# A change to a kernel

A Trainium2 kernel in Tile. Each change is traced through the code before it is run; then its result is given, and at the end why.

## The inputs

From the reference program:

~~~python
D_MODEL = 1024
BATCH = 1
SEQ = 1024
DEPTH = 1
DEC_BATCH = 8
DEC_SEQ = 1
PAST_LEN = 4096
PAGE_SIZE = 128
POOL_WINDOWS = (2, 4, 8, 16)
POOL_GROUPS = len(POOL_WINDOWS)
POOL_GROUP_WIDTH = 128
POOL_WIDTH = POOL_GROUPS * POOL_GROUP_WIDTH
POOL_BUF = max(POOL_WINDOWS) - 1
N_HEADS = 8
N_KV_HEADS = 2
HEAD_DIM = 64
GROUP = N_HEADS // N_KV_HEADS
Q_WIDTH = N_HEADS * HEAD_DIM
KV_WIDTH = N_KV_HEADS * HEAD_DIM
WINDOW = 128
BLOCK = WINDOW
D_FF = ((8 * D_MODEL + 3 * 256 - 1) // (3 * 256)) * 256
IN_WIDTH = POOL_WIDTH + Q_WIDTH + 2 * KV_WIDTH + 2 * D_MODEL
EPS = 1e-6
NEG = -1e30
kernel_name = "gated_pool_swa_hybrid_step"
_drawn_inputs = setup_inputs
def setup_inputs(seed: int = 0) -> dict:
    key = jax.random.key(seed)
    ks = jax.random.split(key, 20)
    w_buf = min(WINDOW, PAST_LEN)
    f32 = jnp.float32
    def nrm(k, shape, scale):
        return jax.random.normal(k, shape, f32) * scale
    return {
        "x_prompt": nrm(ks[0], (BATCH, SEQ, D_MODEL), 1.0),
        "x_sample": nrm(ks[1], (DEC_BATCH, DEC_SEQ, D_MODEL), 1.0),
        "cache_k": nrm(ks[2], (DEPTH, DEC_BATCH, w_buf, N_KV_HEADS, HEAD_DIM), 1.0),
        "cache_v": nrm(ks[3], (DEPTH, DEC_BATCH, w_buf, N_KV_HEADS, HEAD_DIM), 1.0),
        "state_pool": nrm(ks[4], (DEPTH, DEC_BATCH, POOL_BUF, POOL_WIDTH), 1.0),
        "norm1": 1.0 + nrm(ks[5], (DEPTH, D_MODEL), 0.05),
        "w_in": nrm(ks[6], (DEPTH, D_MODEL, IN_WIDTH), D_MODEL ** -0.5),
        "q_norm": 1.0 + nrm(ks[7], (DEPTH, HEAD_DIM), 0.05),
        "k_norm": 1.0 + nrm(ks[8], (DEPTH, HEAD_DIM), 0.05),
        "sinks": nrm(ks[9], (DEPTH, N_HEADS), 0.5),
        "pool_mix_w": nrm(ks[10], (DEPTH, POOL_GROUPS, POOL_GROUP_WIDTH, POOL_GROUP_WIDTH), POOL_GROUP_WIDTH ** -0.5),
        "pool_scale": 1.0 + nrm(ks[11], (DEPTH, POOL_WIDTH), 0.1),
        "w_pool_proj": nrm(ks[12], (DEPTH, POOL_WIDTH, D_MODEL), POOL_WIDTH ** -0.5),
        "w_attn_proj": nrm(ks[13], (DEPTH, Q_WIDTH, D_MODEL), Q_WIDTH ** -0.5),
        "w_out": nrm(ks[14], (DEPTH, D_MODEL, D_MODEL), D_MODEL ** -0.5),
        "norm2": 1.0 + nrm(ks[15], (DEPTH, D_MODEL), 0.05),
        "w_gate": nrm(ks[16], (DEPTH, D_MODEL, D_FF), D_MODEL ** -0.5),
        "w_up": nrm(ks[17], (DEPTH, D_MODEL, D_FF), D_MODEL ** -0.5),
        "w_down": nrm(ks[18], (DEPTH, D_FF, D_MODEL), D_FF ** -0.5),
    }
def setup_inputs(seed=0):
    import zlib
    import numpy as np
    out = dict(_drawn_inputs(seed))
    spreads = {}
    factors = {'q_norm': 8.0, 'sinks': 31.828}
    for name, (base, spread) in spreads.items():
        noise = np.random.default_rng([zlib.crc32(name.encode()), seed]).standard_normal(out[name].shape)
        drawn = base * np.exp(spread * noise) if base else spread * noise
        out[name] = __import__('jax').numpy.asarray(drawn.astype(out[name].dtype))
    for name, factor in factors.items():
        out[name] = (out[name] * factor).astype(out[name].dtype)
    return out
~~~

## The kernel

This version passes the check below. Parts that the changes do not touch are left out, as marked.

~~~python
from contextlib import ExitStack
import concourse.bass as bass
import concourse.tile as tile
from concourse import mybir
from concourse.masks import make_identity
F32 = mybir.dt.float32
F32R = mybir.dt.float32r
I32 = mybir.dt.int32
AF = mybir.ActivationFunctionType
ALU = mybir.AluOpType
AX = mybir.AxisListType
PSUM = bass.MemoryType.PSUM
DRAM = bass.MemoryType.DRAM
P = 128
NS = 8
SEQ = 1024
NT = NS + SEQ
KD = 8
D_FF = 2816
NF = D_FF // P
NEG = -1e30
EPS = 1e-6
CH = ((0, 264), (264, 384), (648, 384))
CB = ((0, 1), (2, 3, 4), (5, 6, 7))
_TC = dict(schedule_with_timeline_sim=True)
GROUPS = ((0, 6), (6, 12), (12, 18), (18, 22))
def hybrid_step(tc, x_prompt, x_sample, cache_k, cache_v, state_pool, norm1, w_in, q_norm, k_norm, sinks,
# ... lines 28 to 31 left out
    V, A, G, T, SP = nc.vector, nc.scalar, nc.gpsimd, nc.tensor, nc.sync
    def pool(name, bufs=1, side="left", **kw):
        es = ExitStack()
        p = es.enter_context(tc.tile_pool(name=name, bufs=bufs, side=side, reuse_waits="tile", **kw))
        return p, es
    def psum_pool(name, bufs):
        es = ExitStack()
        p = es.enter_context(tc.tile_pool(name=name, bufs=bufs, space=PSUM, reuse_waits="tile"))
        return p, es
    const, const_es = pool("const")
    wp, wp_es = pool("wp")
    tmp, tmp_es = pool("tmp", bufs=4)
    scr, scr_es = pool("scr", space=DRAM)
    def t512(name):
        return tmp.tile([P, 512], F32, tag="t512", name=name)
    warm = const.tile([P, 1], F32, name="warm")
    V.memset(warm, 1.0)
    A.activation(warm, warm, AF.Square)
    ident = const.tile([P, P], F32, name="ident")
    make_identity(nc, ident)
    ones = const.tile([P, P], F32, name="ones")
    G.memset(ones, 1.0)
    bones = const.tile([P, P], F32, name="bones")
# ... lines 55 to 57 left out
    mask = const.tile([P, 256], F32, name="mask")
    G.memset(mask, 0.0)
    G.affine_select(out=mask, in_=mask, pattern=[[1, 256]], base=0, channel_multiplier=-1,
                    compare_op=ALU.is_ge, fill=NEG)
    G.affine_select(out=mask, in_=mask, pattern=[[-1, 256]], base=128, channel_multiplier=1,
                    compare_op=ALU.is_ge, fill=NEG)
    mask0 = const.tile([P, 256], F32, name="mask0")
    G.tensor_copy(mask0, mask)
    G.memset(mask0[:, 0:128], NEG)
    icnt = const.tile([P, 16], F32, name="icnt")
    for i in range(16):
        G.memset(icnt[:, i:i + 1], 1.0 / (i + 1))
    bm64 = const.tile([64, 8], F32, name="bm64")
    G.memset(bm64, 1.0)
    G.affine_select(out=bm64, in_=bm64, pattern=[[-8, 8]], base=0, channel_multiplier=1,
                    compare_op=ALU.is_ge, fill=0.0)
    G.affine_select(out=bm64, in_=bm64, pattern=[[8, 8]], base=7, channel_multiplier=-1,
                    compare_op=ALU.is_ge, fill=0.0)
    sinkb = const.tile([P, 8], F32, name="sinkb")
    knb = const.tile([P, 64], F32, name="knb")
    sink64 = const.tile([64, 1], F32, name="sink64")
    def late_vectors():
        SP.dma_start(sinkb, sinks.broadcast_to([P, 8]))
        SP.dma_start(knb, k_norm.broadcast_to([P, 64]))
        for b in range(8):
            SP.dma_start(sink64[8 * b:8 * b + 8, :], sinks.rearrange("o h -> h o"))
    cols = const.tile([P, 22], F32, name="cols")
# ... lines 85 to 87 left out
    knc = cols[:, 21:22]
    qn8 = const.tile([P, 1], F32, name="qn8")
    rq = const.tile([P, 8, 2, 4], F32, name="rq")
    ssq = const.tile([P, 8, 2, 4], F32, name="ssq")
    qks = const.tile([P, 5, NS], F32, name="qks")
    vst = const.tile([NS, P], F32, name="vst")
    def rsqrt(y, v, n, parts, e):
        a = const.tile([P, 40], F32, tag="rs_a", bufs=2, name="rs_a")[:parts, :n]
        e.tensor_scalar(y.bitcast(I32), v.bitcast(I32), -0.5, 1597463007.0, op0=ALU.mult, op1=ALU.add)
        for _ in range(3):
# ... lines 98 to 105 left out
    def rstd_of(ss, n, inv, name, parts=P, e=G):
        v = const.tile([P, 40], F32, tag="rs_v", bufs=2, name="rs_v")[:parts, :n]
        y = const.tile([P, 40], F32, tag="rs_y", bufs=3, name=name)[:parts, :n]
        V.tensor_scalar(v, ss, inv, EPS, op0=ALU.mult, op1=ALU.add)
        rsqrt(y, v, n, parts, e)
        return y
    def wsplit(raw, nk, e=V, p=None, bufs=5):
        hi = (p or wp).tile([P, 4, P], F32R, tag="whi", bufs=bufs, name="whi")[:, :nk]
        lo = (p or wp).tile([P, 4, P], F32R, tag="wlo", bufs=bufs, name="wlo")[:, :nk]
        A.copy(hi, raw)
        e.tensor_sub(lo, raw, hi.bitcast(F32))
        return hi, lo
    def wraw(nk=4):
        return wp.tile([P, 4, P], F32, tag="wraw", bufs=3, name="wraw")[:, :nk]
    def wload(view, k0, k1, c0, e=V):
        us = []
        for k in range(k0, k1, 4):
            n = min(4, k1 - k)
            raw = wraw(n)
            SP.dma_start(raw, view[:, k:k + n, c0:c0 + P])
            us.append((n,) + wsplit(raw, n, e))
        return [(hi[:, i], lo[:, i]) for n, hi, lo in us for i in range(n)]
    def wload_q(j, e=V, p=None, bufs=5):
        us = []
        for k in range(0, 8, 4):
            raw = wraw()
            for half in range(2):
                c0 = 512 + 64 * (j + 4 * half)
                SP.dma_start(raw[:, :, 64 * half:64 * half + 64], win_v[:, k:k + 4, c0:c0 + 64])
            us.append(wsplit(raw, 4, e, p, bufs))
        return [(hi[:, i], lo[:, i]) for hi, lo in us for i in range(4)]
    def wload_attn(c0):
        raw = wraw()
        for half in range(2):
            SP.dma_start(raw[64 * half:64 * half + 64], wap_v[half][:, :, c0:c0 + P])
        hi, lo = wsplit(raw, 4)
        return [(hi[:, i], lo[:, i]) for i in range(4)]
    def mm(ps, ws, rhs):
        n = len(ws)
        for k, (wh, wl) in enumerate(ws):
# ... lines 146 to 148 left out
            T.matmul(ps, lhsT=wl, rhs=xh, start=False, stop=(k == n - 1))
    def split(hi, lo, src, e=V):
        A.copy(hi, src)
        e.tensor_sub(lo, src, hi.bitcast(F32))
    win_v = w_in[0].rearrange("(k p) c -> p k c", p=P)
# ... lines 154 to 159 left out
    xscr = scr.tile([P, KD, NT], F32, name="xscr")
# ... lines 161 to 164 left out
    pend = []
    def defer(fn, n=1):
        pend.append([n, fn])
    def tick():
        for e in list(pend):
            e[0] -= 1
            if e[0] <= 0:
                pend.remove(e)
                e[1]()
    def flush():
        while pend:
            tick()
    u1, u1_es = pool("u1", bufs=28)
    def unit(p, name, dt=F32):
        return p.tile([P, NT], dt, tag="u", name=name)
    ps1, ps1_es = psum_pool("ps1", 8)
    def bank(name):
        return ps1.tile([P, 512], F32, tag="ps", name=name)
    hTh = [unit(u1, f"hTh{k}", F32R) for k in range(KD)]
    hTl = [unit(u1, f"hTl{k}", F32R) for k in range(KD)]
    QTh, QTl = [], []
    bcp, bcp_es = pool("bcp", side="right")
    bc1 = unit(bcp, "bc1")
    t0p, t0p_es = pool("t0p", side="right")
    kvp, kvp_es = pool("kv", side="right")
    Kh = kvp.tile([P, P + SEQ], F32R, name="Kh")
    Kl = kvp.tile([P, P + SEQ], F32R, name="Kl")
    Vh = kvp.tile([P, 8, 192], F32R, name="Vh")
    Vl = kvp.tile([P, 8, 192], F32R, name="Vl")
    st, st_es = pool("st", side="right")
    def vectors(r0, r1):
        rows = t512("rows")
        srcs = [(norm1, 0, 8), (norm2, 8, 8), (pool_scale, 16, 4)]
        for src, r, n in srcs:
            if r0 <= r < r1:
                SP.dma_start(rows[r - r0:r - r0 + n, :P], src.rearrange("o (r c) -> (o r) c", c=P))
        for half in range(2):
            for src, r in ((q_norm, 20), (k_norm, 21)):
                if r0 <= r < r1:
                    SP.dma_start(rows[r - r0:r - r0 + 1, half * 64:half * 64 + 64], src)
        pc = bank("pc")
        T.transpose(pc[:, :r1 - r0], rows[:r1 - r0, :P], ident[:r1 - r0, :r1 - r0])
        V.tensor_copy(cols[:, r0:r1], pc[:, :r1 - r0])
    def vectors2():
        vectors(8, 22)
        V.tensor_scalar(qn8, cols[:, 20:21], 0.125, None, op0=ALU.mult)
        for t in (Kh, Kl):
            G.memset(t[:, 0:P].bitcast(F32), 0.0)
        for t in (Vh, Vl):
            G.memset(t[:, :, 64:128].bitcast(F32), 0.0)
    def norm_load(c):
        tiles = []
        if c == 0:
            xt = st.tile([NS, 1024], F32, name="xs")
            SP.dma_start(xt, x_sample[:, 0])
            tiles.append((NS, 0, xt))
        for i, b in enumerate(CB[c]):
            xt = unit(u1, "xr")
            for q in range(2):
                SP.dma_start(xt[:, 512 * q:512 * q + 512], x_prompt[0, b * P:(b + 1) * P, 512 * q:512 * q + 512])
            tiles.append((P, (NS if c == 0 else 0) + P * i, xt))
        return tiles
    def norm_stats(c, tiles):
        nt = len(tiles)
        ss = const.tile([P, 4], F32, tag="ss", bufs=2, name="ss")
        if c == 0:
            V.memset(ss, 1.0)
        for i, (n, off, xt) in enumerate(tiles):
            junk = unit(u1, "junk")
            if i % 2:
                A.activation(junk[:n, :1024], xt[:n, :1024], AF.Square, accum_out=ss[:n, i:i + 1])
            else:
                V.tensor_tensor_reduce(junk[:n, :1024], xt[:n, :1024], xt[:n, :1024], op0=ALU.mult, op1=ALU.add,
                                       scale=1.0, scalar=0.0, accum_out=ss[:n, i:i + 1])
        return rstd_of(ss[:, :nt], nt, 1.0 / 1024, "rstd1")
    def norm_turn(c, tiles):
        c0, N = CH[c]
        for k in range(KD):
            pt = bank("pt")
            for n, off, xt in tiles:
                T.transpose(pt[:, off:off + n], xt[:n, k * P:(k + 1) * P], ident[:n, :n])
            hi, lo = hTh[k][:, c0:c0 + N], hTl[k][:, c0:c0 + N]
            A.activation(hi, pt[:, :N], AF.Copy, scale=g1[k])
            V.scalar_tensor_tensor(lo, pt[:, :N], g1[k], hi.bitcast(F32), ALU.mult, ALU.subtract)
            xT = st.tile([P, 384], F32, tag="xT", bufs=8, name="xT")[:, :N]
            A.copy(xT, pt[:, :N])
            SP.dma_start(xscr[:, k, c0:c0 + N], xT)
    def norm_bc(c, tiles, rstd):
        c0, N = CH[c]
        pb = bank("pb")
        for i, (n, off, xt) in enumerate(tiles):
            dg = t512("dg")
            V.tensor_scalar(dg[:n, :n], ident[:n, :n], rstd[:n, i:i + 1], None, op0=ALU.mult)
            T.matmul(pb[:, off:off + n], lhsT=ones[:n, :], rhs=dg[:n, :n], start=True, stop=True)
        A.copy(bc1[:, c0:c0 + N], pb[:, :N])
    def bc_of(c):
        return bc1[:, CH[c][0]:CH[c][0] + CH[c][1]]
    def rhs_of(hi, lo, c):
        c0, N = CH[c]
        return lambda k: (hi[k][:, c0:c0 + N], lo[k][:, c0:c0 + N])
    def group(ws, hi, lo, c, ps):
        ps = ps[:, :CH[c][1]]
        mm(ps, ws, rhs_of(hi, lo, c))
        return ps
    def do_k(ws, c):
        N, nb, o = CH[c][1], len(CB[c]), (NS if c == 0 else 0)
        b0 = CB[c][0]
        ps = group(ws, hTh, hTl, c, bank("pk"))
        def rest():
# ... lines 274 to 277 left out
            def token_major():
# ... lines 279 to 283 left out
                ss = const.tile([P, 8], F32, tag="kss", bufs=2, name="kss")[:, :2 * nb]
# ... lines 285 to 295 left out
                def back():
                    pt2 = bank("pk2")[:, :nb * P]
                    for i in range(nb):
                        T.transpose(pt2[:, i * P:(i + 1) * P], kt[:, i * P:(i + 1) * P], ident)
                    sl = slice(P + b0 * P, P + (b0 + nb) * P)
                    A.activation(Kh[:, sl], pt2, AF.Copy, scale=knc)
                    V.scalar_tensor_tensor(Kl[:, sl], pt2, knc, Kh[:, sl].bitcast(F32), ALU.mult, ALU.subtract)
                defer(back, 3)
            tick()
            defer(token_major)
        return rest
    def do_v(ws, c):
        N, nb, o = CH[c][1], len(CB[c]), (NS if c == 0 else 0)
        b0 = CB[c][0]
        ps = group(ws, hTh, hTl, c, bank("pv"))
        def rest():
            vr = t512("vr")[:, :N]
            V.tensor_mul(vr, ps, bc_of(c))
            def token_major():
                pt = bank("pvt")
                for i in range(nb):
                    T.transpose(pt[:, i * P:(i + 1) * P], vr[:, o + i * P:o + (i + 1) * P], ident)
                if c == 0:
                    T.transpose(pt[:NS, 384:512], vr[:, :NS], ident)
                pv = pt[:, :nb * P].rearrange("p (b c) -> p b c", c=P)
                for kv in range(2):
                    A.copy(Vh[:, b0:b0 + nb, 128 * kv:128 * kv + 64], pv[:, :, 64 * kv:64 * kv + 64])
                for kv in range(2):
                    dst = slice(128 * kv, 128 * kv + 64)
                    V.tensor_sub(Vl[:, b0:b0 + nb, dst], pv[:, :, 64 * kv:64 * kv + 64],
                                 Vh[:, b0:b0 + nb, dst].bitcast(F32))
                if c == 0:
                    V.tensor_copy(vst, pt[:NS, 384:512])
                    SP.dma_start(new_v_sample[0, :, 127].rearrange("b h d -> b (h d)"), vst)
                if CB[c][-1] == 7:
                    nv = t512("nv")[:, :P]
                    V.tensor_copy(nv, pt[:, (nb - 1) * P:nb * P])
                    SP.dma_start(new_v_prompt[0, 0].rearrange("t h d -> t (h d)"), nv)
            tick()
            defer(token_major)
        return rest
    def do_q(ws, c, j, bank):
        c0, N = CH[c]
        nb, o, b0 = len(CB[c]), (NS if c == 0 else 0), CB[c][0]
        if c == 0:
            QTh.append(unit(u1, f"QTh{j}", F32R))
            QTl.append(unit(u1, f"QTl{j}", F32R))
        ps = group(ws, hTh, hTl, c, bank("pq"))
        def rest():
            qr = t512("qr")[:, :N]
            V.tensor_mul(qr, ps, bc_of(c))
            hi = QTh[j][:, c0:c0 + N]
            A.activation(hi, qr, AF.Copy, scale=qn8)
            sq = t512("qsq")[:, :N]
            A.activation(sq, qr, AF.Square)
            V.scalar_tensor_tensor(QTl[j][:, c0:c0 + N], qr, qn8, hi.bitcast(F32), ALU.mult, ALU.subtract)
            if c == 0:
                V.tensor_copy(qks[:, j], qr[:, :NS])
            def stats():
                pt = bank("pqt")[:, :nb * P]
                for i in range(nb):
                    T.transpose(pt[:, i * P:(i + 1) * P], sq[:, o + i * P:o + (i + 1) * P], ident)
                V.reduce_sum(ssq[:, b0:b0 + nb, :, j], pt.rearrange("p (b g d) -> p b g d", g=2, d=64), axis=AX.X)
                if j == 3:
                    r = rstd_of(ssq[:, b0:b0 + nb].rearrange("p b g j -> p (b g j)"), nb * 8, 1.0 / 64, "rstdq")
                    V.tensor_copy(rq[:, b0:b0 + nb].rearrange("p b g j -> p (b g j)"), r)
            tick()
            defer(stats)
        return rest
    vectors(0, 8)
    tl = [norm_load(0)]
    wk = wload(win_v, 0, 8, 1024, G)
    tl.append(norm_load(1))
    wv = wload(win_v, 0, 8, 1152, G)
    norm_turn(0, tl[0])
    rs = [norm_stats(0, tl[0])]
    rk = do_k(wk, 0)
    norm_turn(1, tl[1])
    vectors2()
    wq = wload_q(0, G, st, 2)
    tl.append(norm_load(2))
    norm_bc(0, tl[0], rs[0])
    rk()
    rs.append(norm_stats(1, tl[1]))
    do_v(wv, 0)()
    do_q(wq, 0, 0, bank)()
    late_vectors()
    rk = do_k(wk, 1)
    norm_turn(2, tl[2])
    norm_bc(1, tl[1], rs[1])
    rk()
    rs.append(norm_stats(2, tl[2]))
    do_v(wv, 1)()
    do_q(wq, 1, 0, bank)()
    rk = do_k(wk, 2)
    norm_bc(2, tl[2], rs[2])
    rk()
    do_v(wv, 2)()
    do_q(wq, 2, 0, bank)()
    for j in range(1, 3):
        wq = wload_q(j)
        for c in range(3):
            do_q(wq, c, j, bank)()
    flush()
    st_es.close()
    ps1_es.close()
    at, at_es = pool("at", bufs=2, side="right")
    ps2, ps2_es = psum_pool("ps2", 1)
    u = [unit(u1, f"uu{g}") for g in range(4)]
    def ptile(tag, name):
        return ps2.tile([P, 512], F32, tag=tag, bufs=2, name=name)
    tm = [unit(t0p, "t0")]
    class Att:
        pass
    def att_scores(b, kv):
        q0 = NS + P * b
        d0 = 64 * kv
        mk = mask if b else mask0
        a = Att()
        a.pr = pr = at.tile([P, 4, 256], F32, tag="p", bufs=3, name="pr")
        mx = at.tile([P, 4], F32, tag="mx", bufs=3, name="mx")
        nm = at.tile([P, 4], F32, tag="nm", bufs=3, name="nm")
        dn = at.tile([P, 4], F32, tag="dn", bufs=3, name="dn")
        es = at.tile([P, 4], F32, tag="es", bufs=3, name="es")
        kh = Kh[d0:d0 + 64, P * b:P * b + 256]
        kl = Kl[d0:d0 + 64, P * b:P * b + 256]
        for jp in range(2):
            s = ptile("s", "s")
            for jj in range(2):
                j = 2 * jp + jj
                sv = s[:, 256 * jj:256 * jj + 256]
                qh = QTh[j][d0:d0 + 64, q0:q0 + P]
                ql = QTl[j][d0:d0 + 64, q0:q0 + P]
                T.matmul(sv, lhsT=qh, rhs=kh, start=True, stop=False)
                T.matmul(sv, lhsT=qh, rhs=kl, start=False, stop=False)
                T.matmul(sv, lhsT=ql, rhs=kh, start=False, stop=True)
                V.tensor_tensor_reduce(pr[:, j], sv, mk, op0=ALU.add, op1=ALU.max,
                                       scale=rq[:, b, kv, j:j + 1], scalar=sinkb[:, 4 * kv + j:4 * kv + j + 1],
                                       accum_out=mx[:, j:j + 1])
        V.tensor_scalar(nm, mx, -1.0, None, op0=ALU.mult)
        V.tensor_sub(es, sinkb[:, 4 * kv:4 * kv + 4], mx)
        for j in range(4):
            A.activation(pr[:, j], pr[:, j], AF.Exp, bias=nm[:, j:j + 1], accum_out=dn[:, j:j + 1])
        A.activation(es, es, AF.Exp)
        V.tensor_add(dn, dn, es)
        V.reciprocal(dn, dn)
        for j in range(4):
            a.ins = G.tensor_scalar(pr[:, j], pr[:, j], dn[:, j:j + 1], None, op0=ALU.mult)
        return a
    def att_transpose(b, kv, a):
        a.ph, a.pl = {}, {}
        for hf in ((0, 1) if b else (1,)):
            pt = ptile("t", "pt")
            for j in range(4):
                T.transpose(pt[:, P * j:P * j + P], a.pr[:, j, P * hf:P * hf + P], ident)
            a.ph[hf] = at.tile([P, 512], F32R, tag="ph", bufs=3, name="ph")
            a.pl[hf] = at.tile([P, 512], F32R, tag="pl", bufs=3, name="pl")
            split(a.ph[hf], a.pl[hf], pt)
    py = [None]
    def att_values(b, kv, a):
        q0 = NS + P * b
        d0 = 64 * kv
        halves = (0, 1) if b else (1,)
        if kv == 0:
            py[0] = ptile("y", "py")
        i, n = 0, 3 * len(halves)
        for hf in halves:
            vh = Vh[:, b - 1 + hf, d0:d0 + P]
            vl = Vl[:, b - 1 + hf, d0:d0 + P]
            for lh, rh in ((vh, a.ph), (vh, a.pl), (vl, a.ph)):
                T.matmul(py[0], lhsT=lh, rhs=rh[hf], start=(kv == 0 and i == 0), stop=(kv == 1 and i == n - 1))
                i += 1
        if kv == 1:
            for j in range(4):
                A.copy(QTh[j][:, q0:q0 + P], py[0][:, P * j:P * j + P])
            for j in range(4):
                V.tensor_sub(QTl[j][:, q0:q0 + P], py[0][:, P * j:P * j + P], QTh[j][:, q0:q0 + P].bitcast(F32))
    sums = const.tile([P, 4, 8], F32, name="sums")
    def pool_state():
        sm = t512("sps")
        SP.dma_start(sm[:120], state_pool[0].rearrange("b t c -> (b t) c"))
        pt = ptile("t", "pts")
        for g in range(4):
            T.transpose(pt[:, 120 * g:120 * g + 120], sm[:120, P * g:P * g + P], ident[:120, :120])
        stT = pt[:, 0:480].rearrange("p (g b t) -> p g b t", g=4, b=8)
        for g in range(4):
            V.reduce_sum(sums[:, g], stT[:, g, :, 16 - (2 << g):15], axis=AX.X)
    def u_group(g, c):
        c0, N = CH[c]
        if c == 0:
            wu_[0] = wload(win_v, 0, 8, P * g)
        ps = group(wu_[0], hTh, hTl, c, ptile("mm", "pu"))
        V.tensor_mul(u[g][:, c0:c0 + N], ps, bc_of(c))
        tick()
    wu_ = [None]
    def pool_means(g):
        w = 2 << g
        ug = u[g]
        po = bank3("po")
        T.transpose(po[:15, 0:P], ug[:, NT - 15:NT], ident)
        T.transpose(po[:NS, P:2 * P], ug[:, 0:NS], ident)
        ob = t512("ob")
        V.tensor_copy(ob[:15, 0:P], po[:15, 0:P])
        V.tensor_copy(ob[:NS, P:2 * P], po[:NS, P:2 * P])
        SP.dma_start(new_pool_prompt[0, 0, :, P * g:P * g + P], ob[:15, 0:P])
        SP.dma_start(new_pool_sample[0, :, 14, P * g:P * g + P], ob[:NS, P:2 * P])
        V.tensor_add(sums[:, g], sums[:, g], ug[:, 0:NS])
        src = ug[:, NS:NT]
        sw = [unit(u2, "sw")[:, :SEQ] for _ in range(min(2, g + 1))]
        for i in range(g + 1):
            d = 1 << i
            dst = sw[i % 2]
            V.tensor_add(dst[:, d:], src[:, d:], src[:, :SEQ - d])
            V.tensor_copy(dst[:, :d], src[:, :d])
            src = dst
        out = ug[:, NS:NT]
        hd = const.tile([P, 16], F32, tag="hd", bufs=2, name="hd")[:, :w]
        V.tensor_mul(hd, src[:, :w], icnt[:, :w])
        V.tensor_sub(hd, hd, out[:, :w])
        V.scalar_tensor_tensor(out, src, 1.0 / w, out, ALU.mult, ALU.subtract)
        V.tensor_copy(out[:, :w], hd)
        V.scalar_tensor_tensor(ug[:, 0:NS], sums[:, g], 1.0 / w, ug[:, 0:NS], ALU.mult, ALU.subtract)
        Eh.append(unit(u2, "Eh", F32R))
        El.append(unit(u2, "El", F32R))
        for c0, N in CH:
            split(Eh[g][:, c0:c0 + N], El[g][:, c0:c0 + N], ug[:, c0:c0 + N])
    def sample_attention():
        sm = at.tile([P, 40], F32, tag="sm", bufs=1, name="sqs")
# ... lines 524 to 565 left out
        mx = at.tile([64, 4], F32, tag="smx", bufs=1, name="smx")
# ... lines 567 to 574 left out
        z = at.tile([64, 8], F32, tag="sz", bufs=1, name="sz")
# ... lines 576 to 595 left out
        yv = pY[:, 0:64].rearrange("p (b h) -> p h b", h=8)
        for kv in range(2):
            d = slice(64 * kv, 64 * kv + 64)
            for j in range(4):
                A.copy(QTh[j][d, 0:NS], yv[d, 4 * kv + j])
        for kv in range(2):
            d = slice(64 * kv, 64 * kv + 64)
            for j in range(4):
                V.tensor_sub(QTl[j][d, 0:NS], yv[d, 4 * kv + j], QTh[j][d, 0:NS].bitcast(F32))
    wq = wload_q(3)
    bq = lambda name: ptile("mm" if name == "pq" else "t", name)
    do_q(wq, 0, 3, bq)()
    fill = [lambda c=c: do_q(wq, c, 3, bq)() for c in (1, 2)]
    fill += [lambda g=g, c=c: u_group(g, c) for g in range(4) for c in range(3)]
    wg0 = []
    def gate0(c):
        if c == 0:
            wg0.append(wload(win_v, 0, 8, 1280))
        ps = group(wg0[0], hTh, hTl, c, ptile("mm", "pg0"))
        V.tensor_mul(tm[0][:, CH[c][0]:CH[c][0] + CH[c][1]], ps, bc_of(c))
        tick()
    fill += [lambda c=c: gate0(c) for c in range(3)]
    flush()
    pool_state()
    sample = sample_attention()
    units = [(b, kv) for b in range(8) for kv in range(2)]
    live = {}
    for i in range(len(units) + 2):
        if i < 16:
            live[i] = att_scores(*units[i])
        if fill:
            fill.pop(0)()
        else:
            tick()
        if 0 <= i - 1 < 16:
            att_transpose(*units[i - 1], live[i - 1])
        if 0 <= i - 2 < 16:
            att_values(*units[i - 2], live[i - 2])
        if i >= 2:
            next(sample, None)
    for _ in sample:
        pass
    flush()
# ... lines 639 to 641 left out
    u2, u2_es = pool("u2", bufs=11, side="right")
    ps3, ps3_es = psum_pool("ps3", 8)
    def bank3(name):
        return ps3.tile([P, 512], F32, tag="ps", name=name)
    with tc.issue_after(live[15].ins.ins):
        shift_caches()
    Eh, El = [], []
    raw = wraw()
    SP.dma_start(raw, pool_mix_w[0].rearrange("g c d -> c g d"))
    mh, ml = wsplit(raw, 4)
    def mix(g):
        for c in range(3):
            c0, N = CH[c]
            ps = bank3("pm")[:, :N]
            mm(ps, [(mh[:, g], ml[:, g])], lambda k: (Eh[g][:, c0:c0 + N], El[g][:, c0:c0 + N]))
            A.activation(Eh[g][:, c0:c0 + N], ps, AF.Copy, scale=psc[g])
            V.scalar_tensor_tensor(El[g][:, c0:c0 + N], ps, psc[g], Eh[g][:, c0:c0 + N].bitcast(F32),
                                   ALU.mult, ALU.subtract)
    def gate(col0, m, out):
        ws = wload(win_v, 0, 8, col0 + P * m)
        for c in range(3):
            c0, N = CH[c]
            ps = group(ws, hTh, hTl, c, bank3("pg"))
            V.tensor_mul(out[:, c0:c0 + N], ps, bc_of(c))
            A.activation(out[:, c0:c0 + N], out[:, c0:c0 + N], AF.Sigmoid)
            tick()
    A.activation(tm[0], tm[0], AF.Sigmoid)
    for m in range(1, 8):
        tm.append(unit(u2 if m < 4 else u1, f"t{m}"))
        if m < 5:
            pool_means(m - 1)
            defer(lambda g=m - 1: mix(g), 4)
        gate(1280, m, tm[m])
    flush()
    for m in range(8):
        ws = wload(wpp_v, 0, 4, P * m)
        for c in range(3):
            c0, N = CH[c]
            ps = group(ws, Eh, El, c, bank3("pa"))
            V.tensor_mul(tm[m][:, c0:c0 + N], ps, tm[m][:, c0:c0 + N])
    sg = []
    for m in range(8):
        sg.append(unit(u2, f"sg{m}"))
        gate(2304, m, sg[m])
    Mh, Ml = [], []
    for m in range(8):
        ws = wload_attn(P * m)
        Mh.append(unit(u1, "mh", F32R))
        Ml.append(unit(u1, "ml", F32R))
        for c in range(3):
            c0, N = CH[c]
            ps = group(ws, QTh, QTl, c, bank3("pb2"))
            s = sg[m][:, c0:c0 + N]
            V.tensor_mul(s, ps, s)
            V.tensor_add(s, tm[m][:, c0:c0 + N], s)
            split(Mh[m][:, c0:c0 + N], Ml[m][:, c0:c0 + N], s)
    x2 = []
    for m in range(8):
        x2m = unit(u1 if m > 3 else u2 if m else t0p, f"x2_{m}")
        SP.dma_start(x2m, xscr[:, m])
        x2.append(x2m)
    h2h = [unit(u1 if k < 4 else u2, f"h2h{k}", F32R) for k in range(8)]
    h2l = [unit(u1 if k < 4 else u2, f"h2l{k}", F32R) for k in range(8)]
    bc2 = unit(bcp, "bc2")
    acc = [None] * 3
    def out_proj(ws, m, c):
        c0, N = CH[c]
        ps = group(ws, Mh, Ml, c, bank3("pw"))
        xv = x2[m][:, c0:c0 + N]
        V.tensor_add(xv, ps, xv)
        hi, lo = h2h[m][:, c0:c0 + N], h2l[m][:, c0:c0 + N]
        A.activation(hi, xv, AF.Copy, scale=g2[m])
# ... lines 714 to 726 left out
    def norm2_stats(c):
        c0, N = CH[c]
        nb, o = len(CB[c]), (NS if c == 0 else 0)
# ... lines 730 to 732 left out
        ss = const.tile([P, 4], F32, tag="ss", bufs=2, name="ss2")
# ... lines 734 to 751 left out
    for m in range(8):
        ws = wload(wo_v, 0, 8, P * m)
        for c in range(3):
            out_proj(ws, m, c)
            if m == 7:
                defer(lambda c=c: norm2_stats(c))
    def m_gate(ws, c):
        c0, N = CH[c]
        ps = group(ws, h2h, h2l, c, bank3("pg2"))
# ... lines 761 to 764 left out
        return s
    def m_up(ws, c, s, sh, sl):
        c0, N = CH[c]
        ps = group(ws, h2h, h2l, c, bank3("pu2"))
# ... lines 769 to 772 left out
    for f0, f1 in GROUPS:
        sh, sl = [], []
# ... lines 775 to 781 left out
        last = f1 == NF
        for m in range(8):
            ws = wload(wd_v, f0, f1, P * m)
            for c in range(3):
# ... lines 786 to 804 left out
                if last:
                    defer(store)
    flush()
    for e in (u2_es, t0p_es, bcp_es, ps3_es, u1_es, scr_es, tmp_es, wp_es, const_es):
        e.close()
_INS = ["x_prompt", "x_sample", "cache_k", "cache_v", "state_pool", "norm1", "w_in", "q_norm", "k_norm", "sinks",
        "pool_mix_w", "pool_scale", "w_pool_proj", "w_attn_proj", "w_out", "norm2", "w_gate", "w_up", "w_down"]
_OUTS = [(1, 1024, 1024), (8, 1, 1024), (1, 1, 128, 2, 64), (1, 1, 128, 2, 64), (1, 1, 15, 512),
         (1, 8, 128, 2, 64), (1, 8, 128, 2, 64), (1, 8, 15, 512)]
def kernel(**inputs):
# ... lines 815 to 819 left out
    for name in _INS:
        a = _np.ascontiguousarray(inputs[name])
        arrays[f"in_{name}_dram"] = a
        args.append(nc.dram_tensor(f"in_{name}_dram", a.shape, mybir.dt.from_np(a.dtype), kind="ExternalInput").ap())
    for i, shape in enumerate(_OUTS):
        args.append(nc.dram_tensor(f"out_{i}_dram", shape, F32, kind="ExternalOutput").ap())
# ... lines 826 to 830 left out
~~~

## The check

Each version is built for the chip and then run in the instruction-level simulator with its race detector on. The run must end, and the outputs must be finite and agree with the reference within bounds. A version can fail by a data race, a semaphore race, a deadlock, NaN or inf, wrong values, a read of memory that it has not written, or a refusal by the build. The simulator fills memory that was never written with NaN and refuses most reads of bytes that still belong to an earlier tile. Tile gives a tile its slot at its first write; tiles of one tag take their slots in the order in which the code first writes them, while other ready work may be reordered; a deadlock over slots is found when the kernel is built. The race detector takes semaphore waits and drains, with what follows from them, as order. Queue order serves between TensorE's matmuls and transposes, except in the row-tile case below; on another engine it does not order a compute instruction's write after an earlier compute instruction's read, whatever the distance. It also counts as data races, when nothing orders them, two engines on one PSUM bank and 32-partition quadrant, reads included; two matmuls from different row tiles of one tiling mode into one bank and quadrant; and two Pool instructions in which different Q7 cores both read or both write the same 16 partitions, the cores being counted from each operand's start partition. A wait on an engine's compute instruction covers its earlier compute instructions. Most reads of SBUF or PSUM bytes last written under another tensor's name are refused, padding included.

## Change 1, to the kernel above

~~~diff
--- before.py
+++ after.py
@@ -23,6 +23,9 @@
 CH = ((0, 264), (264, 384), (648, 384))
 CB = ((0, 1), (2, 3, 4), (5, 6, 7))
 _TC = dict(schedule_with_timeline_sim=True)
+FILLS = (2, 2, 2, 1, 1, 1, 1, 1, 1, 1, 1, 1, 1, 1, 1, 2, 3, 4)
+NG = 3
+HALF = ((slice(0, 64), slice(64, 128)), (slice(64, 128), slice(0, 64)))
 GROUPS = ((0, 6), (6, 12), (12, 18), (18, 22))
 def hybrid_step(tc, x_prompt, x_sample, cache_k, cache_v, state_pool, norm1, w_in, q_norm, k_norm, sinks,
                 pool_mix_w, pool_scale, w_pool_proj, w_attn_proj, w_out, norm2, w_gate, w_up, w_down,
@@ -55,15 +58,12 @@
     G.memset(bones, 0.0)
     G.memset(bones[0:64, 0:64], 1.0)
     G.memset(bones[64:128, 64:128], 1.0)
-    mask = const.tile([P, 256], F32, name="mask")
+    mask = const.tile([P, 384], F32, name="mask")
     G.memset(mask, 0.0)
-    G.affine_select(out=mask, in_=mask, pattern=[[1, 256]], base=0, channel_multiplier=-1,
+    G.affine_select(out=mask, in_=mask, pattern=[[1, 384]], base=0, channel_multiplier=-1,
                     compare_op=ALU.is_ge, fill=NEG)
-    G.affine_select(out=mask, in_=mask, pattern=[[-1, 256]], base=128, channel_multiplier=1,
+    G.affine_select(out=mask, in_=mask, pattern=[[-1, 384]], base=128, channel_multiplier=1,
                     compare_op=ALU.is_ge, fill=NEG)
-    mask0 = const.tile([P, 256], F32, name="mask0")
-    G.tensor_copy(mask0, mask)
-    G.memset(mask0[:, 0:128], NEG)
     icnt = const.tile([P, 16], F32, name="icnt")
     for i in range(16):
         G.memset(icnt[:, i:i + 1], 1.0 / (i + 1))
@@ -109,7 +109,7 @@
         V.tensor_scalar(v, ss, inv, EPS, op0=ALU.mult, op1=ALU.add)
         rsqrt(y, v, n, parts, e)
         return y
-    def wsplit(raw, nk, e=V, p=None, bufs=5):
+    def wsplit(raw, nk, e=V, p=None, bufs=4):
         hi = (p or wp).tile([P, 4, P], F32R, tag="whi", bufs=bufs, name="whi")[:, :nk]
         lo = (p or wp).tile([P, 4, P], F32R, tag="wlo", bufs=bufs, name="wlo")[:, :nk]
         A.copy(hi, raw)
@@ -125,7 +125,7 @@
             SP.dma_start(raw, view[:, k:k + n, c0:c0 + P])
             us.append((n,) + wsplit(raw, n, e))
         return [(hi[:, i], lo[:, i]) for n, hi, lo in us for i in range(n)]
-    def wload_q(j, e=V, p=None, bufs=5):
+    def wload_q(j, e=V, p=None, bufs=4):
         us = []
         for k in range(0, 8, 4):
             raw = wraw()
@@ -182,15 +182,15 @@
         return ps1.tile([P, 512], F32, tag="ps", name=name)
     hTh = [unit(u1, f"hTh{k}", F32R) for k in range(KD)]
     hTl = [unit(u1, f"hTl{k}", F32R) for k in range(KD)]
-    QTh, QTl = [], []
+    QA, QB = [], []
     bcp, bcp_es = pool("bcp", side="right")
     bc1 = unit(bcp, "bc1")
-    t0p, t0p_es = pool("t0p", side="right")
+    t0p, t0p_es = pool("t0p", bufs=2, side="right")
+    kp, kp_es = pool("kp", bufs=3, side="right")
     kvp, kvp_es = pool("kv", side="right")
-    Kh = kvp.tile([P, P + SEQ], F32R, name="Kh")
-    Kl = kvp.tile([P, P + SEQ], F32R, name="Kl")
-    Vh = kvp.tile([P, 8, 192], F32R, name="Vh")
-    Vl = kvp.tile([P, 8, 192], F32R, name="Vl")
+    Kh = [unit(kp, f"Kh{kv}", F32R) for kv in range(2)]
+    Kl = unit(kp, "Kl", F32R)
+    VV = kvp.tile([P, 8, 4, 64], F32R, name="VV")
     st, st_es = pool("st", side="right")
     def vectors(r0, r1):
         rows = t512("rows")
@@ -208,10 +208,6 @@
     def vectors2():
         vectors(8, 22)
         V.tensor_scalar(qn8, cols[:, 20:21], 0.125, None, op0=ALU.mult)
-        for t in (Kh, Kl):
-            G.memset(t[:, 0:P].bitcast(F32), 0.0)
-        for t in (Vh, Vl):
-            G.memset(t[:, :, 64:128].bitcast(F32), 0.0)
     def norm_load(c):
         tiles = []
         if c == 0:
@@ -297,9 +293,12 @@
                     pt2 = bank("pk2")[:, :nb * P]
                     for i in range(nb):
                         T.transpose(pt2[:, i * P:(i + 1) * P], kt[:, i * P:(i + 1) * P], ident)
-                    sl = slice(P + b0 * P, P + (b0 + nb) * P)
-                    A.activation(Kh[:, sl], pt2, AF.Copy, scale=knc)
-                    V.scalar_tensor_tensor(Kl[:, sl], pt2, knc, Kh[:, sl].bitcast(F32), ALU.mult, ALU.subtract)
+                    sl = slice(b0 * P, (b0 + nb) * P)
+                    for kv, (d, e) in enumerate(HALF):
+                        A.activation(Kh[kv][d, sl], pt2[d], AF.Copy, scale=knc[d])
+                        V.scalar_tensor_tensor(Kl[d, sl], pt2[d], knc[d], Kh[kv][d, sl].bitcast(F32),
+                                               ALU.mult, ALU.subtract)
+                        G.tensor_copy(Kh[kv][e, sl], Kh[kv][d, sl])
                 defer(back, 3)
             tick()
             defer(token_major)
@@ -317,13 +316,8 @@
                     T.transpose(pt[:, i * P:(i + 1) * P], vr[:, o + i * P:o + (i + 1) * P], ident)
                 if c == 0:
                     T.transpose(pt[:NS, 384:512], vr[:, :NS], ident)
-                pv = pt[:, :nb * P].rearrange("p (b c) -> p b c", c=P)
-                for kv in range(2):
-                    A.copy(Vh[:, b0:b0 + nb, 128 * kv:128 * kv + 64], pv[:, :, 64 * kv:64 * kv + 64])
-                for kv in range(2):
-                    dst = slice(128 * kv, 128 * kv + 64)
-                    V.tensor_sub(Vl[:, b0:b0 + nb, dst], pv[:, :, 64 * kv:64 * kv + 64],
-                                 Vh[:, b0:b0 + nb, dst].bitcast(F32))
+                vb = VV[:, b0:b0 + nb]
+                split(vb[:, :, 0:4:3], vb[:, :, 1:3], pt[:, :nb * P].rearrange("p (b g d) -> p b g d", g=2, d=64))
                 if c == 0:
                     V.tensor_copy(vst, pt[:NS, 384:512])
                     SP.dma_start(new_v_sample[0, :, 127].rearrange("b h d -> b (h d)"), vst)
@@ -334,21 +328,23 @@
             tick()
             defer(token_major)
         return rest
-    def do_q(ws, c, j, bank):
+    def do_q(ws, c, j, bank, last=False):
         c0, N = CH[c]
         nb, o, b0 = len(CB[c]), (NS if c == 0 else 0), CB[c][0]
         if c == 0:
-            QTh.append(unit(u1, f"QTh{j}", F32R))
-            QTl.append(unit(u1, f"QTl{j}", F32R))
+            QA.append(unit(u1, f"QA{j}", F32R))
+            QB.append(unit(u1, f"QB{j}", F32R))
         ps = group(ws, hTh, hTl, c, bank("pq"))
         def rest():
             qr = t512("qr")[:, :N]
             V.tensor_mul(qr, ps, bc_of(c))
-            hi = QTh[j][:, c0:c0 + N]
-            A.activation(hi, qr, AF.Copy, scale=qn8)
+            qa, qb = QA[j][:, c0:c0 + N], QB[j][:, c0:c0 + N]
+            for q, (d, e) in zip((qa, qb), HALF):
+                A.activation(q[d], qr[d], AF.Copy, scale=qn8[d])
             sq = t512("qsq")[:, :N]
             A.activation(sq, qr, AF.Square)
-            V.scalar_tensor_tensor(QTl[j][:, c0:c0 + N], qr, qn8, hi.bitcast(F32), ALU.mult, ALU.subtract)
+            for q, (d, e) in zip((qa, qb), HALF):
+                V.scalar_tensor_tensor(q[e], qr[d], qn8[d], q[d].bitcast(F32), ALU.mult, ALU.subtract)
             if c == 0:
                 V.tensor_copy(qks[:, j], qr[:, :NS])
             def stats():
@@ -356,7 +352,7 @@
                 for i in range(nb):
                     T.transpose(pt[:, i * P:(i + 1) * P], sq[:, o + i * P:o + (i + 1) * P], ident)
                 V.reduce_sum(ssq[:, b0:b0 + nb, :, j], pt.rearrange("p (b g d) -> p b g d", g=2, d=64), axis=AX.X)
-                if j == 3:
+                if last:
                     r = rstd_of(ssq[:, b0:b0 + nb].rearrange("p b g j -> p (b g j)"), nb * 8, 1.0 / 64, "rstdq")
                     V.tensor_copy(rq[:, b0:b0 + nb].rearrange("p b g j -> p (b g j)"), r)
             tick()
@@ -365,37 +361,40 @@
     vectors(0, 8)
     tl = [norm_load(0)]
     wk = wload(win_v, 0, 8, 1024, G)
+    wv = wload(win_v, 0, 8, 1152, G)
+    wq = wload_q(0, G, st, 2)
     tl.append(norm_load(1))
-    wv = wload(win_v, 0, 8, 1152, G)
     norm_turn(0, tl[0])
+    after = [do_k(wk, 0)]
     rs = [norm_stats(0, tl[0])]
-    rk = do_k(wk, 0)
+    after.append(do_v(wv, 0))
     norm_turn(1, tl[1])
+    after.append(do_q(wq, 0, 0, bank))
     vectors2()
-    wq = wload_q(0, G, st, 2)
     tl.append(norm_load(2))
     norm_bc(0, tl[0], rs[0])
-    rk()
     rs.append(norm_stats(1, tl[1]))
-    do_v(wv, 0)()
-    do_q(wq, 0, 0, bank)()
-    late_vectors()
     rk = do_k(wk, 1)
+    for f in after:
+        f()
     norm_turn(2, tl[2])
+    rv = do_v(wv, 1)
     norm_bc(1, tl[1], rs[1])
     rk()
+    rv()
+    late_vectors()
+    do_q(wq, 1, 0, bank)()
     rs.append(norm_stats(2, tl[2]))
-    do_v(wv, 1)()
-    do_q(wq, 1, 0, bank)()
     rk = do_k(wk, 2)
+    rv = do_v(wv, 2)
     norm_bc(2, tl[2], rs[2])
     rk()
-    do_v(wv, 2)()
+    rv()
     do_q(wq, 2, 0, bank)()
-    for j in range(1, 3):
-        wq = wload_q(j)
-        for c in range(3):
-            do_q(wq, c, j, bank)()
+    wqs = {}
+    for j in (1, 2):
+        wqs[j] = wload_q(j)
+        do_q(wqs[j], 0, j, bank)()
     flush()
     st_es.close()
     ps1_es.close()
@@ -404,32 +403,33 @@
     u = [unit(u1, f"uu{g}") for g in range(4)]
     def ptile(tag, name):
         return ps2.tile([P, 512], F32, tag=tag, bufs=2, name=name)
-    tm = [unit(t0p, "t0")]
+    tm = [unit(t0p, f"t{m}") for m in range(2)]
     class Att:
         pass
     def att_scores(b, kv):
         q0 = NS + P * b
-        d0 = 64 * kv
-        mk = mask if b else mask0
+        d = HALF[kv][0]
+        k0 = P * max(b - 1, 0)
+        mk = mask[:, 0:256] if b else mask[:, 128:384]
         a = Att()
         a.pr = pr = at.tile([P, 4, 256], F32, tag="p", bufs=3, name="pr")
         mx = at.tile([P, 4], F32, tag="mx", bufs=3, name="mx")
         nm = at.tile([P, 4], F32, tag="nm", bufs=3, name="nm")
         dn = at.tile([P, 4], F32, tag="dn", bufs=3, name="dn")
         es = at.tile([P, 4], F32, tag="es", bufs=3, name="es")
-        kh = Kh[d0:d0 + 64, P * b:P * b + 256]
-        kl = Kl[d0:d0 + 64, P * b:P * b + 256]
+        q_all = (QA, QB)[kv]
+        kh = Kh[kv][:, k0:k0 + 256]
+        kl = Kl[d, k0:k0 + 256]
         for jp in range(2):
             s = ptile("s", "s")
             for jj in range(2):
                 j = 2 * jp + jj
                 sv = s[:, 256 * jj:256 * jj + 256]
-                qh = QTh[j][d0:d0 + 64, q0:q0 + P]
-                ql = QTl[j][d0:d0 + 64, q0:q0 + P]
-                T.matmul(sv, lhsT=qh, rhs=kh, start=True, stop=False)
-                T.matmul(sv, lhsT=qh, rhs=kl, start=False, stop=False)
-                T.matmul(sv, lhsT=ql, rhs=kh, start=False, stop=True)
-                V.tensor_tensor_reduce(pr[:, j], sv, mk, op0=ALU.add, op1=ALU.max,
+                T.matmul(sv, lhsT=q_all[j][:, q0:q0 + P], rhs=kh, start=True, stop=False)
+                T.matmul(sv, lhsT=q_all[j][d, q0:q0 + P], rhs=kl, start=False, stop=True)
+            for jj in range(2):
+                j = 2 * jp + jj
+                V.tensor_tensor_reduce(pr[:, j], s[:, 256 * jj:256 * jj + 256], mk, op0=ALU.add, op1=ALU.max,
                                        scale=rq[:, b, kv, j:j + 1], scalar=sinkb[:, 4 * kv + j:4 * kv + j + 1],
                                        accum_out=mx[:, j:j + 1])
         V.tensor_scalar(nm, mx, -1.0, None, op0=ALU.mult)
@@ -440,36 +440,42 @@
         V.tensor_add(dn, dn, es)
         V.reciprocal(dn, dn)
         for j in range(4):
-            a.ins = G.tensor_scalar(pr[:, j], pr[:, j], dn[:, j:j + 1], None, op0=ALU.mult)
+            if j == 0:
+                a.ins = G.tensor_scalar(pr[:, j], pr[:, j], dn[:, j:j + 1], None, op0=ALU.mult)
+            elif j == 3:
+                A.activation(pr[:, j], pr[:, j], AF.Copy, scale=dn[:, j:j + 1])
+            else:
+                V.tensor_scalar(pr[:, j], pr[:, j], dn[:, j:j + 1], None, op0=ALU.mult)
         return a
     def att_transpose(b, kv, a):
         a.ph, a.pl = {}, {}
-        for hf in ((0, 1) if b else (1,)):
+        for hf in range(min(b + 1, 2)):
             pt = ptile("t", "pt")
             for j in range(4):
                 T.transpose(pt[:, P * j:P * j + P], a.pr[:, j, P * hf:P * hf + P], ident)
             a.ph[hf] = at.tile([P, 512], F32R, tag="ph", bufs=3, name="ph")
             a.pl[hf] = at.tile([P, 512], F32R, tag="pl", bufs=3, name="pl")
             split(a.ph[hf], a.pl[hf], pt)
-    py = [None]
+    yt = [None]
     def att_values(b, kv, a):
         q0 = NS + P * b
-        d0 = 64 * kv
-        halves = (0, 1) if b else (1,)
+        d, e = HALF[kv]
         if kv == 0:
-            py[0] = ptile("y", "py")
-        i, n = 0, 3 * len(halves)
-        for hf in halves:
-            vh = Vh[:, b - 1 + hf, d0:d0 + P]
-            vl = Vl[:, b - 1 + hf, d0:d0 + P]
-            for lh, rh in ((vh, a.ph), (vh, a.pl), (vl, a.ph)):
-                T.matmul(py[0], lhsT=lh, rhs=rh[hf], start=(kv == 0 and i == 0), stop=(kv == 1 and i == n - 1))
-                i += 1
+            yt[0] = t512("yt")
+        y = yt[0]
+        py = ptile("y", "py")
+        n = min(b + 1, 2)
+        for hf in range(n):
+            vv = VV[:, max(b - 1, 0) + hf, 2 * kv:2 * kv + 2].rearrange("p g d -> p (g d)")
+            T.matmul(py, lhsT=vv, rhs=a.ph[hf], start=(hf == 0), stop=False)
+            T.matmul(py, lhsT=vv, rhs=a.pl[hf], start=False, stop=(hf == n - 1))
+        A.copy(y[d], py[e])
+        V.tensor_add(y[d], py[d], y[d])
         if kv == 1:
             for j in range(4):
-                A.copy(QTh[j][:, q0:q0 + P], py[0][:, P * j:P * j + P])
+                a.ya = A.copy(QA[j][:, q0:q0 + P], y[:, P * j:P * j + P])
             for j in range(4):
-                V.tensor_sub(QTl[j][:, q0:q0 + P], py[0][:, P * j:P * j + P], QTh[j][:, q0:q0 + P].bitcast(F32))
+                a.yv = V.tensor_sub(QB[j][:, q0:q0 + P], y[:, P * j:P * j + P], QA[j][:, q0:q0 + P].bitcast(F32))
     sums = const.tile([P, 4, 8], F32, name="sums")
     def pool_state():
         sm = t512("sps")
@@ -501,7 +507,7 @@
         SP.dma_start(new_pool_sample[0, :, 14, P * g:P * g + P], ob[:NS, P:2 * P])
         V.tensor_add(sums[:, g], sums[:, g], ug[:, 0:NS])
         src = ug[:, NS:NT]
-        sw = [unit(u2, "sw")[:, :SEQ] for _ in range(min(2, g + 1))]
+        sw = [unit(u2 if g < 3 else u1, "sw")[:, :SEQ] for _ in range(min(2, g + 1))]
         for i in range(g + 1):
             d = 1 << i
             dst = sw[i % 2]
@@ -515,8 +521,8 @@
         V.scalar_tensor_tensor(out, src, 1.0 / w, out, ALU.mult, ALU.subtract)
         V.tensor_copy(out[:, :w], hd)
         V.scalar_tensor_tensor(ug[:, 0:NS], sums[:, g], 1.0 / w, ug[:, 0:NS], ALU.mult, ALU.subtract)
-        Eh.append(unit(u2, "Eh", F32R))
-        El.append(unit(u2, "El", F32R))
+        Eh.append(unit(u2 if g < 3 else u1, "Eh", F32R))
+        El.append(unit(u2 if g < 3 else u1, "El", F32R))
         for c0, N in CH:
             split(Eh[g][:, c0:c0 + N], El[g][:, c0:c0 + N], ug[:, c0:c0 + N])
     def sample_attention():
@@ -597,52 +603,60 @@
         for kv in range(2):
             d = slice(64 * kv, 64 * kv + 64)
             for j in range(4):
-                A.copy(QTh[j][d, 0:NS], yv[d, 4 * kv + j])
+                A.copy(QA[j][d, 0:NS], yv[d, 4 * kv + j])
         for kv in range(2):
             d = slice(64 * kv, 64 * kv + 64)
             for j in range(4):
-                V.tensor_sub(QTl[j][d, 0:NS], yv[d, 4 * kv + j], QTh[j][d, 0:NS].bitcast(F32))
-    wq = wload_q(3)
-    bq = lambda name: ptile("mm" if name == "pq" else "t", name)
-    do_q(wq, 0, 3, bq)()
-    fill = [lambda c=c: do_q(wq, c, 3, bq)() for c in (1, 2)]
-    fill += [lambda g=g, c=c: u_group(g, c) for g in range(4) for c in range(3)]
-    wg0 = []
-    def gate0(c):
-        if c == 0:
-            wg0.append(wload(win_v, 0, 8, 1280))
-        ps = group(wg0[0], hTh, hTl, c, ptile("mm", "pg0"))
-        V.tensor_mul(tm[0][:, CH[c][0]:CH[c][0] + CH[c][1]], ps, bc_of(c))
-        tick()
-    fill += [lambda c=c: gate0(c) for c in range(3)]
-    flush()
-    pool_state()
-    sample = sample_attention()
-    units = [(b, kv) for b in range(8) for kv in range(2)]
-    live = {}
-    for i in range(len(units) + 2):
-        if i < 16:
-            live[i] = att_scores(*units[i])
-        if fill:
-            fill.pop(0)()
-        else:
+                V.tensor_sub(QB[j][d, 0:NS], yv[d, 4 * kv + j], QA[j][d, 0:NS].bitcast(F32))
+    if True:
+        wqs[3] = wload_q(3)
+        bq = lambda name: ptile("mm" if name == "pq" else "t", name)
+        do_q(wqs[3], 0, 3, bq, True)()
+        def q_fill(j, c, load, last=False):
+            if load:
+                wqs[j] = wload_q(j)
+            do_q(wqs[j], c, j, bq, last)()
+        fill = [lambda a=a: q_fill(*a) for a in ((3, 1, False), (2, 1, False), (1, 1, True, True),
+                                                 (1, 2, False), (2, 2, True), (3, 2, True, True))]
+        fill += [lambda g=g, c=c: u_group(g, c) for g in range(4) for c in range(3)]
+        wg = [None]
+        def gate_fill(m, c):
+            if c == 0:
+                wg[0] = wload(win_v, 0, 8, 1280 + P * m)
+                if m > 1:
+                    tm.append(unit(kp, f"t{m}"))
+            ps = group(wg[0], hTh, hTl, c, ptile("mm", "pg0"))
+            V.tensor_mul(tm[m][:, CH[c][0]:CH[c][0] + CH[c][1]], ps, bc_of(c))
             tick()
-        if 0 <= i - 1 < 16:
-            att_transpose(*units[i - 1], live[i - 1])
-        if 0 <= i - 2 < 16:
-            att_values(*units[i - 2], live[i - 2])
-        if i >= 2:
-            next(sample, None)
-    for _ in sample:
-        pass
-    flush()
+        fill += [lambda m=m, c=c: gate_fill(m, c) for m in range(NG) for c in range(3)]
+        flush()
+        pool_state()
+        sample = sample_attention()
+        units = [(b, kv) for b in range(8) for kv in range(2)]
+        live = {}
+        for i, nf in enumerate(FILLS):
+            if i < 16:
+                live[i] = att_scores(*units[i])
+            for _ in range(nf):
+                fill.pop(0)()
+            if not nf:
+                tick()
+            if 0 <= i - 1 < 16:
+                att_transpose(*units[i - 1], live[i - 1])
+            if 0 <= i - 2 < 16:
+                att_values(*units[i - 2], live[i - 2])
+            if i >= 3:
+                next(sample, None)
+        for _ in sample:
+            pass
+        flush()
     ps2_es.close()
     at_es.close()
     kvp_es.close()
-    u2, u2_es = pool("u2", bufs=11, side="right")
+    u2, u2_es = pool("u2", bufs=7, side="right")
     ps3, ps3_es = psum_pool("ps3", 8)
     def bank3(name):
-        return ps3.tile([P, 512], F32, tag="ps", name=name)
+        return ps3.tile([P, 512], F32, tag="p2" if name == "po" else "ps", bufs=2 if name == "po" else 6, name=name)
     with tc.issue_after(live[15].ins.ins):
         shift_caches()
     Eh, El = [], []
@@ -665,12 +679,16 @@
             V.tensor_mul(out[:, c0:c0 + N], ps, bc_of(c))
             A.activation(out[:, c0:c0 + N], out[:, c0:c0 + N], AF.Sigmoid)
             tick()
-    A.activation(tm[0], tm[0], AF.Sigmoid)
-    for m in range(1, 8):
-        tm.append(unit(u2 if m < 4 else u1, f"t{m}"))
-        if m < 5:
-            pool_means(m - 1)
-            defer(lambda g=m - 1: mix(g), 4)
+    with tc.issue_after(live[15].ya.ins):
+        for m in range(NG):
+            A.activation(tm[m], tm[m], AF.Sigmoid)
+    for m in range(NG, 8):
+        tm.append(unit(kp if m < 5 else u2 if m < 6 else u1, f"t{m}"))
+        g = m - NG
+        if g < 4:
+            with tc.issue_after(live[15].yv.ins):
+                pool_means(g)
+            defer(lambda g=g: mix(g), 4)
         gate(1280, m, tm[m])
     flush()
     for m in range(8):
@@ -681,7 +699,7 @@
             V.tensor_mul(tm[m][:, c0:c0 + N], ps, tm[m][:, c0:c0 + N])
     sg = []
     for m in range(8):
-        sg.append(unit(u2, f"sg{m}"))
+        sg.append(unit(u2 if m < 6 else u1, f"sg{m}"))
         gate(2304, m, sg[m])
     Mh, Ml = [], []
     for m in range(8):
@@ -690,14 +708,14 @@
         Ml.append(unit(u1, "ml", F32R))
         for c in range(3):
             c0, N = CH[c]
-            ps = group(ws, QTh, QTl, c, bank3("pb2"))
+            ps = group(ws, QA, QB, c, bank3("pb2"))
             s = sg[m][:, c0:c0 + N]
             V.tensor_mul(s, ps, s)
             V.tensor_add(s, tm[m][:, c0:c0 + N], s)
             split(Mh[m][:, c0:c0 + N], Ml[m][:, c0:c0 + N], s)
     x2 = []
     for m in range(8):
-        x2m = unit(u1 if m > 3 else u2 if m else t0p, f"x2_{m}")
+        x2m = unit(u1 if m > 3 else kp if m > 1 else t0p, f"x2_{m}")
         SP.dma_start(x2m, xscr[:, m])
         x2.append(x2m)
     h2h = [unit(u1 if k < 4 else u2, f"h2h{k}", F32R) for k in range(8)]
@@ -805,7 +823,7 @@
                 if last:
                     defer(store)
     flush()
-    for e in (u2_es, t0p_es, bcp_es, ps3_es, u1_es, scr_es, tmp_es, wp_es, const_es):
+    for e in (u2_es, kp_es, t0p_es, bcp_es, ps3_es, u1_es, scr_es, tmp_es, wp_es, const_es):
         e.close()
 _INS = ["x_prompt", "x_sample", "cache_k", "cache_v", "state_pool", "norm1", "w_in", "q_norm", "k_norm", "sinks",
         "pool_mix_w", "pool_scale", "w_pool_proj", "w_attn_proj", "w_out", "norm2", "w_gate", "w_up", "w_down"]
~~~

### Trace

1. Hunks in order.
   - FILLS, NG and HALF are constants.
   - `mask` grows to 384 columns and `mask0` goes.
   - `whi`/`wlo` drop from 5 buffers to 4.
   - QTh/QTl become QA/QB, holding hi in one partition half and lo in the other.
   - `t0p` gets 2 slots. A new pool `kp` has 3 slots for Kh[0], Kh[1] and Kl. V becomes `VV`, and the memsets go.
   - K `back` writes by halves plus a Pool copy, and V goes through `split`.
   - do_q writes halves and takes a `last` flag. The prologue is reordered.
   - Attention does two matmuls per head, and values go through `yt`.
   - The fills are rescheduled, with gates 0 to 2 inside the attention loop.
   - `u2` drops from 11 slots to 7. `ps3` splits into tags of 6 and 2 banks.
   - tm, sw, Eh/El, sg and x2 move between `u1`, `u2`, `kp` and `t0p`. The closing list gains `kp_es`.

2. Mask. The surviving columns satisfy p <= col <= p+128. Blocks b>0 use 0:256 as before. For b=0, `mask[:, 128:384]` with key column c means c+128 <= p+128, so c <= p: causal. Keys 0..255 are blocks 0 and 1, both written at c=0 since CB[0]=(0,1). Columns 128..255 are masked, and att_transpose takes only hf=0. This agrees with the values side, which uses block `max(b-1, 0)+hf` = 0.

3. Scores. QA[j] holds hi of head half 0 in partitions 0:64 and lo of it in 64:128; QB is mirrored. Kh[kv] holds hi K in both halves, through `G.tensor_copy(Kh[kv][e, sl], Kh[kv][d, sl])`. The 128-row matmul gives (qhi+qlo)·khi, and the 64-row one adds qhi·klo. Is that a row-tile race in bank `s`? Within a unit every 64-row matmul has the same d, and the 128-row one is another tiling mode, so the check's row-tile clause does not name the pair. The next unit's bank waits for the VectorE reader. The Pool copies write disjoint `sl` ranges from cores 0 to 3, and no other printed Pool instruction touches those bytes.

4. Operands of the half writes. `V.scalar_tensor_tensor(q[e], qr[d], qn8[d], q[d]...)` has all its inputs on d; only the output moves to e. The Trainium skill's VectorE page ties its hang to two SBUF inputs in different quadrants, which is absent here. `vb[:, :, 0:4:3]` picks groups 0 and 3, giving three free dims (nb, 2, 64). Group pairs are [hi0, lo0] and [lo1, hi1], so for kv=1 `py[e]` (0:64) is lo and `py[d]` is hi. y[d] is their sum, correct for both.

5. Fills. The FILLS sum is 6+12+9=27; the list is 6 q, 12 u and 9 gate fills, also 27. Chunk 1 of j=3,2,1 and chunk 2 of j=1,2,3 are done by i=2. The statistics of the last one run at the tick of i=3. Block 2 is scored at i=4 and block 5 at i=10, so rq is written first.

6. Weights with 4 slots. wk and wv fill them, and wq for j=0 sits in `st`. Later wqs[3] replaces wqs[1] (chunk 0 done), the reloaded wqs[1] replaces wqs[3] after (3,1), the reloaded wqs[2] replaces the earlier wqs[2] after (2,1), and the reloaded wqs[3] takes the slots of wqs[1] after (1,2). Each replaced tile has had its last read by then.

7. `yt` and t512 (4 slots). At i=2 the live tiles are the sq of (2,2), then qr and sq of (3,2), then yt. The tick inside (3,2) frees the first sq. Four suffice in the printed code. sample_attention's use of the tag is partly left out and is not judged.

8. `kp` during attention. Does tm[2] need a slot while K is live? gate_fill(2, 0) comes at i=17, and the last scores are at i=15, so a K slot can be released without help from a later write. tm[3] and tm[4] take the other two.

9. `u1` (28 slots) after attention: 16 hT, 8 QA/QB, 4 u. pool_means(0..2) free three u tiles. pool_means(3) takes two for sw and one for Eh; El reuses a freed sw, tm[6] the other, and tm[7] takes u[3]'s slot. That totals 28, exactly full. After the projection, Eh3/El3 give way to sg6 and sg7, and then Mh/Ml take the 16 hT slots. It fits.

10. `u2` (7 slots) up to the gates. Eh0-2 and El0-2 are six, and tm[5] is the seventh. The sw tiles of g=2 come with four E tiles live, six in all; Eh2 is the seventh, El2 follows on a released sw, then tm[5]. Then sg0..5 replace the six E tiles. It fits.

11. `u2` after that. x2 no longer uses it: m=0,1 go to `t0p`, m=2,3 to `kp`, m=4..7 to `u1`. The unchanged line is `h2h = [unit(u1 if k < 4 else u2, f"h2h{k}", F32R) for k in range(8)]`, with the same form for h2l. So h2h4..7 and h2l4..7 draw on `u2`: 4+4 = 8 tiles of tag "u", against `pool("u2", bufs=7, side="right")`. The passing version had 3 x2 tiles plus these 8, exactly 11. The new figure is one short.

12. Can one of the eight be released early? out_proj(m) writes column block m of h2h and h2l. Part of it is left out, but the `hi` write is printed, and m_gate's `group(ws, h2h, h2l, c, ...)` reads all eight k of both lists. m_up reads them again, for every GROUPS entry. By m=6 the live `u2` tiles are h2h4, h2l4, h2h5, h2l5, h2h6 and h2l6: six. At m=7 one of h2h7/h2l7 takes the seventh slot and the other has none. sg0..5 and tm[5] are already gone, so nothing older is left to free.

13. Follow the wait. The last tile's first write waits for a release of one of the seven. Each is released only after its last m_gate/m_up reader. The first m_gate chain reads k=7 of both lists and needs the tile that has no slot, and later f iterations read the seven again. That is a cycle, independent of engine timing. The spare third slot of `kp` belongs to another pool and cannot serve.

14. Space. `kp`, `VV` and the second `t0p` slot add 3200 bytes over the old K, V and t0p. wp loses 4096 and the masks lose 512. Later, `u2` loses 4 units while `kp` and `t0p` hold 4 more. There is no growth, so no refusal for space. The right-side pools close in stack order: u2, kp, t0p, bcp.

15. Weighing. The arithmetic of masks, halves and values closes, and `u1`, `kp` and the weight slots balance. The eight h2 tiles in seven `u2` slots do not, on any schedule. The forecast is a slot deadlock found when the kernel is built, before any simulated value exists.

Verdict before the run: it deadlocks (chance of passing: 4 in 100).

### Result

The version deadlocked.

~~~text
DeadlockException: Deadlock detected!
Tile h2l7_5570 (needed by I-6343, InstTensorScalarPtr from kernel.py::732) is waiting for a slot of tag 'u' of pool 'u2' (bufs=7); all of that tag's slots are held by h2h4_5559, h2h5_5560, h2h6_5561, h2h7_5562, h2l4_5567, h2l5_5568, h2l6_5569.
Tile whi_6712 (needed by I-6714, InstTensorCopy from kernel.py::115) is waiting for a slot of tag 'whi' (without tag= or offset=, a tile's tag is its name) of pool 'wp' (bufs=4); all of that tag's slots are held by whi_6460, whi_6466, whi_6472, whi_6478.
Tile wraw_6728 (needed by I-6729, InstDMACopy from kernel.py::125) is waiting for a slot of tag 'wraw' (without tag= or offset=, a tile's tag is its name) of pool 'wp' (bufs=3); all of that tag's slots are held by wraw_6710, wraw_6716, wraw_6722.
If the tiles on a line above must be live at the same time, raise bufs= for their tag or give some of them another tag.
  line 844, in kernel: with tile.TileContext(nc, schedule_with_timeline_sim=True) as tc:
~~~

## Trying a fix

Steps 11 to 13 found this fault: h2l7 is the eighth tile of tag 'u' in pool 'u2' (bufs=7), and the seven named holders are the other h2 tiles. The waits for whi and wraw follow from it. The third `kp` slot is free then.

~~~diff
--- before.py
+++ after.py
@@ -720,5 +720,5 @@
         x2.append(x2m)
     h2h = [unit(u1 if k < 4 else u2, f"h2h{k}", F32R) for k in range(8)]
-    h2l = [unit(u1 if k < 4 else u2, f"h2l{k}", F32R) for k in range(8)]
+    h2l = [unit(u1 if k < 4 else u2 if k < 7 else kp, f"h2l{k}", F32R) for k in range(8)]
     bc2 = unit(bcp, "bc2")
     acc = [None] * 3
~~~

Seven h2 tiles now fill the seven `u2` slots, and x2_2, x2_3 and h2l7 fill the three of `kp`, after tm[2], tm[3] and tm[4] have had their last read. No pool grows, and `kp` stays open to the end. The remaining risk is a fault that the deadlock hid, such as a race around the 64-row matmuls or the Pool copies of K; the trace found none, so a pass is likely. Chance of passing: 87 in 100.

The patched version passed the check.

The run confirms that h2l7 in `kp` lets the build finish and that the two weight waits were consequences; the patched version was not run on a chip. It cures the fault and keeps the whole change. The first write of h2l7 now waits only for the last use of an earlier tile in `kp`, and the readers of h2l7 are not needed for that. It gives up the spare `kp` slot. Placing another of the eight there would serve too. No race appeared at the 64-row matmuls or the Pool copies of K.

## Why change 1 failed

A tag needs a slot for every tile of it that must be live at once, and a tile that waits for a slot must not be needed by the readers that would free one. The rule comes from the message's advice on `bufs=` and from the check's terms, which give a tile its slot at its first write. Before the change, the larger `u2` held all its x2 and h2 tiles together, so the late first writes waited at most for tiles of earlier phases, whose last readers need none of the h2 tiles.

On a chip. The build stops while the instructions are being ordered, so no program exists and nothing reaches a chip.

The trace in hindsight. Steps 11 to 13 decided it. The message confirms the last tile as h2l7, one of the two that step 12 left open.

Step 7 left the t512 use in sample_attention unjudged, and step 12 rested on the printed part of out_proj. The patched version differs in the h2l line alone and passes, so the fills, weight slots and half-partition attention of steps 2 to 10 hold in the simulator. Step 13 was right that the spare `kp` slot cannot serve a `u2` tile by itself; drawing the tile from `kp` is what makes it usable.

To carry over. When a change cuts a pool's `bufs` and moves tiles between pools, recount every later phase that draws on the tag, the unchanged lines included, and compare the tiles live together until their last reader with the new number.
